# A change to a kernel

A Trainium2 kernel in Tile. Each change is traced through the code before it is run; then its result is given, and at the end why.

## The inputs

From the reference program:

~~~python
D_MODEL = 1024
BATCH = 1
SEQ = 256
DEPTH = 2
GRID_W = 64
CTX_LEN = 256
N_BRANCH = 3
MIX_W = 512
SHORT_CONV = 4
DN_H = 4
DN_DK = 128
DN_DV = MIX_W // DN_H
DN_W = DN_H * DN_DK
DN_CHUNK = 64
LRU_W = MIX_W
LRU_G = 8
LRU_BS = LRU_W // LRU_G
LRU_C = 8.0
DA_H = 4
DA_D = 64
DA_DV = MIX_W // DA_H
DA_QW = DA_H * 2 * DA_D
ATTN_BLOCK = 128
ROPE_BASE = 10000.0
ROPE_NF = DA_D // 4
D_FF = -(-8 * D_MODEL // (3 * 256)) * 256
SPLIT = (DN_W, DN_W, DN_H * DN_DV, DN_H * DN_DV, 2 * DN_H, 2 * DN_H, LRU_W, LRU_W, DA_QW, DA_QW, DA_H * DA_DV, N_BRANCH * D_MODEL)
IN_COLS = sum(SPLIT)
kernel_name = 'hybrid_gdn_rglru_diffattn_prefix_dit'
_first_inputs = setup_inputs
_narrow_inputs = setup_inputs
~~~

The reference program's inputs, by name, type and shape:

~~~text
x: float32 [1, 256, 1024]
c: float32 [1, 1024]
ctx: float32 [1, 256, 1024]
c_ctx: float32 [1024]
w_mod: float32 [2, 1024, 6144]
b_mod: float32 [2, 6144]
norm_mix: float32 [2, 1024]
norm_ffn: float32 [2, 1024]
w_in: float32 [2, 1024, 7696]
dn_conv: float32 [2, 4, 1536]
dn_a_log: float32 [2, 2, 4]
dn_dt_bias: float32 [2, 2, 4]
dn_norm: float32 [2, 128]
lru_conv_w: float32 [2, 4, 512]
lru_conv_b: float32 [2, 512]
lru_wa: float32 [2, 2, 8, 64, 64]
lru_ba: float32 [2, 2, 512]
lru_wi: float32 [2, 2, 8, 64, 64]
lru_bi: float32 [2, 2, 512]
lru_lambda: float32 [2, 2, 512]
da_lambda: float32 [2, 4, 64]
da_norm: float32 [2, 128]
w_branch: float32 [2, 3, 512, 1024]
w_out: float32 [2, 1024, 1024]
w_ffn_gate: float32 [2, 1024, 2816]
w_ffn_up: float32 [2, 1024, 2816]
w_ffn_down: float32 [2, 2816, 1024]
norm_final: float32 [1024]
~~~

## The kernel

This version passes the check below. Parts that the changes do not touch are left out, as marked.

~~~python
import math
from contextlib import ExitStack
import numpy as np
import concourse.bass as bass
import concourse.tile as tile
from concourse import mybir
F32 = mybir.dt.float32
F32R = mybir.dt.float32r
F16 = mybir.dt.float16
AF = mybir.ActivationFunctionType
ALU = mybir.AluOpType
AX = mybir.AxisListType
# ... lines 13 to 29 stand in the diff
D = 1024
T = 512
H = 4
FF = 2816
NF = FF // 128
LEVELS = (1, 2, 4, 8, 16, 32)
CTX, LAT, ALL = slice(0, 256), slice(256, 512), slice(0, 512)
_V = {}
_n = 0
for _name, _w in (("nm", 8), ("nf", 8), ("bm", 48), ("dcw", 48), ("lcw", 16), ("lcb", 4), ("lba", 8), ("lbi", 8),
                  ("lam", 8), ("dnn", 1), ("dan", 1), ("dtb", 1), ("alog", 1)):
# ... lines 41 to 48 left out
def _consts():
# ... lines 50 to 60 left out
    c[:, 512:768] = np.sin(ang) * np.where((p % 32) < 16, -1.0, 1.0)[:, None]
    for d in range(2):
        for n, b in enumerate(LEVELS):
# ... lines 64 to 78 left out
def _layout(x, c, ctx, c_ctx, w_mod, b_mod, norm_mix, norm_ffn, w_in, dn_conv, dn_a_log, dn_dt_bias, dn_norm,
# ... lines 80 to 88 left out
    a["wmod"] = w_mod
# ... lines 90 to 92 left out
    for l in range(L):
        def put(name, val):
            vec[:, l * NVL + _V[name]:][:, :val.shape[1]] = val
        put("nm", fm(norm_mix[l]))
        put("nf", fm(norm_ffn[l]))
        put("bm", fm(b_mod[l]))
# ... lines 99 to 122 left out
    a["dal"] = np.ascontiguousarray(da_lambda.reshape(L, 1, 256))
    gw = np.zeros((L, 128, 2, 2, 4, 128), np.float32)
    for n, w in enumerate((lru_wa, lru_wi)):
# ... lines 126 to 128 left out
    a["gw"] = gw.reshape(L, 128, 2048)
    w = np.zeros((L, NW, 128, 8, 128), np.float32)
    def cols(m):
        n = m.shape[1] // 128
        return m.reshape(-1, 128, n, 128).transpose(2, 1, 0, 3)
    for l in range(L):
# ... lines 135 to 140 left out
        for at, c0, n in ((W_K, 512, 4), (W_Q, 0, 4), (W_V, 1024, 4), (W_LX, 2064, 4), (W_DQ, 3088, 4), (W_DK, 3600, 4),
                          (W_DV, 4112, 4), (W_Z, 1536, 4), (W_LY, 2576, 4), (W_G, 4624, 24)):
            w[l, at:at + n] = cols(wi[:, c0:c0 + n * 128])
# ... lines 144 to 148 left out
        dn = np.zeros((8, 128, 24, 128), np.float32)
        dn[:, :, :NF] = cols(w_ffn_down[l])
        w[l, W_DN:W_DN + 24] = dn.reshape(8, 128, 3, 8, 128).transpose(0, 2, 1, 3, 4).reshape(24, 128, 8, 128)
    a["w"] = w.reshape(L, NW, 128, 1024)
    return a
def build(tc, I, out, dbg=None):
    nc = tc.nc
    V, S, G, PE, SP = nc.vector, nc.scalar, nc.gpsimd, nc.tensor, nc.sync
    es = ExitStack()
    def pool(name, bufs=1, **k):
# ... lines 159 to 166 left out
    def nm(s):
        uid[0] += 1
        return f"{s}_{uid[0]}"
# ... lines 170 to 173 left out
    def psum(**n):
        if banks:
            banks.pop("exit")()
        p = tc.tile_pool(name=nm("pp"), bufs=1, space=PSUM, reuse_waits="tile")
        banks.update(pool=p.__enter__(), exit=lambda: p.__exit__(None, None, None), n=n)
    def bank(tag="dn", dt=F32):
        return banks["pool"].tile([128, 512], dt, tag=tag, name=nm(tag), bufs=banks["n"][tag])
# ... lines 181 to 188 left out
    psum(mm=2, pg=2, dn=3, md=1)
    cst = cp.tile([128, NF32], F32, name="cst")
    vec = cp.tile([128, NV], F32, name="vec")
    s_act = cp.tile([128, 8, 32], F32, name="s_act")
    ident = cst[:, 0:128]
    ones = cst[:, 128:256]
# ... lines 195 to 199 left out
    def vc(l, name, j=0, n=1):
        o = l * NVL + _V[name] + j
        return vec[:, o:o + n]
# ... lines 203 to 205 left out
    HALVES = (slice(0, 64), slice(64, 128))
    how = {"hi": [S], "lo": [V]}
    def slab(l, n, a=0, b=8, early=300):
        k = slice(a, b)
# ... lines 210 to 212 left out
        with tc.high_priority(offset=early) if early else ExitStack():
            SP.dma_start(r32[:, k], I["w"][l, n].rearrange("p (k c) -> p k c", k=8)[:, k])
        with tc.high_priority(offset=400):
            eh, el = [e.pop(0) for e in how.values()]
            (eh.copy if eh is S else eh.tensor_copy)(hi[:, k], r32[:, k])
            el.tensor_tensor(lo[:, k], in0=r32[:, k], in1=hi.bitcast(F32)[:, k], op=ALU.subtract)
            how["hi"].append(eh)
            how["lo"].append(el)
        return hi, lo
    def gemm(ps, w, ks, xs, tk, first=True, last=True):
        hi, lo = w
        n = len(ks)
        for i, k in enumerate(ks):
            xh, xl = xs[i]
            PE.matmul(ps, lhsT=hi[:, k], rhs=xh[:, tk], start=first and i == 0, stop=False)
            PE.matmul(ps, lhsT=hi[:, k], rhs=xl[:, tk], start=False, stop=False)
            PE.matmul(ps, lhsT=lo[:, k], rhs=xh[:, tk], start=False, stop=last and i == n - 1)
    def split(y, hi, lo, eng=None):
        S.copy(hi, y)
        (eng or G).tensor_tensor(lo, in0=y, in1=hi.bitcast(F32), op=ALU.subtract)
        return hi, lo
# ... lines 234 to 274 stand in the diff
            self.acc = p.tile([128, 512], F32, tag="nacc", name=nm("nacc"), bufs=1)
            tc.keep_in_program_order(S.preload_act_table_set("sqrt_and_others"))
        def add(self, k, hk, tk):
            if k == 0:
                S.activation(self.acc[:, tk], hk[:, tk], AF.Square)
                return
            sq = self.p.tile([128, 512], F32, tag=self.sq, name=nm("nsq"), bufs=self.nsq)
            S.activation(sq[:, tk], hk[:, tk], AF.Square)
            V.tensor_tensor(self.acc[:, tk], in0=self.acc[:, tk], in1=sq[:, tk], op=ALU.add)
        def root(self, tk):
            n = (tk.stop - tk.start) // 128
            ps = bank()
            for c in range(n):
                o = tk.start + c * 128
                PE.matmul(ps[:, c:c + 1], lhsT=self.acc[:, o:o + 128], rhs=ones[:, 0:1], start=True, stop=True)
# ... lines 290 to 293 left out
        def close(self, tk):
            r = self.root(tk)
            n = r.shape[1]
            dg = self.p.tile([128, 512], F32, tag=self.rs, name=nm("dg"), bufs=self.nrs)
            V.tensor_tensor(dg.rearrange("p (c t) -> p c t", t=128)[:, :n], in0=ident.unsqueeze(1).to_broadcast([128, n, 128]),
                            in1=r.unsqueeze(2).to_broadcast([128, n, 128]), op=ALU.mult)
            ps = bank()
            PE.matmul(ps[:, tk], lhsT=ones, rhs=dg[:, :128 * n], start=True, stop=True)
            rs = self.p.tile([128, 512], F32, tag=self.rs, name=nm("nrs"), bufs=self.nrs)
            S.copy(rs[:, tk], ps[:, tk])
            return rs, ps
    def new_u():
        return [[up.tile([128, 512], F32R, tag=t, name=nm(t)) for t in ("uh", "ul")] for _ in range(8)]
    def modulate(u, h, rs, l, which, tk, p, tag="nt", bufs=4, ks=range(8)):
        for k in ks:
            t = p.tile([128, 512], F32, tag=tag, name=nm("nt"), bufs=bufs)
            hi, lo = u[k]
            for sl, i in ((CTX, 1), (LAT, 0)):
                if tk in (ALL, sl):
                    a = amod[l][which][:, k, i:i + 1]
                    b = modT[l][:, which * 24 + k, i:i + 1]
                    if k % 2 == 0:
                        V.scalar_tensor_tensor(t[:, sl], in0=h[k][:, sl], scalar=a, in1=rs[:, sl], op0=ALU.mult, op1=ALU.mult)
                        S.activation(hi[:, sl], t[:, sl], AF.Identity, bias=b)
                        V.scalar_tensor_tensor(lo[:, sl], in0=t[:, sl], scalar=b, in1=hi.bitcast(F32)[:, sl], op0=ALU.add,
                                               op1=ALU.subtract)
                    else:
                        G.tensor_tensor(t[:, sl], in0=h[k][:, sl], in1=rs[:, sl], op=ALU.mult)
# ... lines 322 to 341 stand in the diff
            for ps, w in ws:
                gemm(ps[:, tk], w, range(8), u, tk)
        return u, {n: w[0] for (n, _), w in zip(first, ws)}
    FIRST = ((W_AB, "mm"), (W_K, "pg"))
    hd = dp.tile([128, 8, 512], F32, name="hd")
    lvd = dp.tile([128, 2 * len(LEVELS) * 64], F16, name="lvd")
    def new_h():
        t = [hp.tile([128, 4, 512], F32, tag="h", name=nm("h")) for _ in range(2)]
        return [t[k // 4][:, k % 4] for k in range(8)]
    sp, done_sp = scope("st")
    s_in = sp.tile([128, 8, 32], F32, name="s_in")
# ... lines 353 to 355 left out
    first = ("mm", "mm", "pg", "pg", "md", "dn")[:NFIRST]
    nfst = len(first)
    pre = {n: bank(b) for n, b in enumerate(first)}
    for k in range(8):
        SP.dma_start(h[k], I["hin"][:, k])
        nn.add(k, h[k], ALL)
    SP.dma_start(cst[:, 0:256], I["cst"][:, 0:256])
    SP.dma_start(s_in, I["cc"])
    SP.dma_start(vec, I["vec"])
    S.activation(s_act, s_in, AF.Tanh, scale=0.5)
    V.scalar_tensor_tensor(s_act, in0=s_act, scalar=1.0, in1=s_in, op0=ALU.add, op1=ALU.mult)
    V.tensor_scalar(s_act, in0=s_act, scalar1=0.5, scalar2=None, op0=ALU.mult)
    V.tensor_copy(id16, ident)
    V.tensor_scalar(neg16, in0=ident, scalar1=-1.0, scalar2=None, op0=ALU.mult)
    for r in HALVES:
        V.tensor_copy(idh[r], ident[r, r])
    rs, _ = nn.close(ALL)
    def quarter(i):
        mod_unit(0, i, "dn", sp, MB)
        mod_unit(0, 4 + i, "dn", sp, MB)
        w32 = sp.tile([128, nfst, 2, 128], F32, tag="w32", name=nm("w32"), bufs=2)
        SP.dma_start(w32, I["w"][0, 0:nfst].rearrange("n p (k c) -> p n k c", k=8)[:, :, 2 * i:2 * i + 2])
        modulate(u, h, rs, 0, 0, ALL, sp, bufs=8, ks=range(2 * i, 2 * i + 2))
        return w32
    w32 = quarter(0)
    for i in range(4):
        whi, wlo = [sp.tile([128, nfst, 2, 128], F32R, tag=t, name=nm(t), bufs=2) for t in ("whi", "wlo")]
        for n in range(nfst):
            S.copy(whi[:, n], w32[:, n])
            V.tensor_tensor(wlo[:, n], in0=w32[:, n], in1=whi.bitcast(F32)[:, n], op=ALU.subtract)
        if i < 3:
            w32 = quarter(i + 1)
        for n, ps in pre.items():
# ... lines 389 to 398 stand in the diff
        TK = slice(512 - W, 512)
        O = slice(0, W)
        lam0 = 0.8 - 0.6 * math.exp(-0.3 * l)
        for k in range(8):
            tap(f"u{l}", u[k][0].bitcast(F32))
        mp, done_mp = scope("mix")
        oacc = mp.tile([128, 4, W], F32, name=nm("oacc"))
        fp, done_fp = scope("fil")
        xq, done_x = scope("cv")
        def f4(w=512, dtype=F32):
            return fp.tile([128, 4, 512], dtype, tag="f4", name=nm("f"), bufs=3)[:, :, :w]
        def v2(t):
            return t[:, :, :256], t[:, :, 256:]
        rot = ["mm"]
        def proj(n, tk, tag=None):
            if n in pre:
                return pre.pop(n)
            if tag is None:
                tag = rot[0]
                rot.append(rot.pop(0))
            ps = bank(tag)
# ... lines 420 to 422 left out
        def rstd4(x, w, scale, bias, lnc, p):
            sq = p.tile([128, 4, 512], F32, tag="r4", name=nm("sq"), bufs=1)[:, :, :w]
            S.activation(sq, x, AF.Square)
            ps = bank()
            with tc.high_priority(offset=60):
                for j in range(4):
                    PE.matmul(ps[32 * j:32 * j + 32, :w], lhsT=ones[:, 0:32], rhs=sq[:, j], start=True, stop=True,
                              tile_position=(0, 32 * j))
# ... lines 431 to 435 left out
            SP.dma_start(rd[:, :w], rs[0:128:32])
            r4 = p.tile([128, 4, 512], F32, tag="r4", name=nm("r4"), bufs=1)[:, :, :w]
            SP.dma_start(r4, rd[:, :w].partition_broadcast(128))
# ... lines 439 to 442 left out
        V.tensor_scalar(dnw, in0=vc(l, "dnn"), scalar1=0.5, scalar2=None, op0=ALU.mult)
        V.tensor_scalar(daw, in0=vc(l, "dan"), scalar1=1.0 - lam0, scalar2=None, op0=ALU.mult)
        V.tensor_scalar(hba, in0=vc(l, "lba", 0, 8), scalar1=0.5, scalar2=None, op0=ALU.mult)
        V.tensor_scalar(hbi, in0=vc(l, "lbi", 0, 8), scalar1=0.5, scalar2=None, op0=ALU.mult)
# ... lines 447 to 457 left out
        dn, done_dn = scope("dn")
        pa, done_pa = scope("pa")
        WT = 520
        def tt(tag, w=512):
            return pa.tile([128, WT], F32, tag=tag, name=nm(tag), bufs={"ta": 2, "tb": 3, "tc": 2}[tag])[:, :w]
        def dt(tag, bufs, dtype=F32):
            return dn.tile([128, 4, 128], dtype, tag=tag, name=nm(tag), bufs=bufs)
        def conv(ps, w, bias, y):
            n = ps.shape[1] // 256
# ... lines 467 to 471 left out
            S.copy(xp[:, :, 1:257], pv)
# ... lines 473 to 479 left out
        rot[:] = ["mm", "pg"]
# ... lines 481 to 483 left out
        V.tensor_scalar(spx, in0=ab, scalar1=cc("sgn"), scalar2=vc(l, "dtb"), op0=ALU.mult, op1=ALU.add)
        later = []
        def flush(keep=0):
            while len(later) > keep:
                later.pop(0)()
        def qkv(n, j, tk, s4, i):
            w = tk.stop - tk.start
            p = proj(n, tk)
            flush(KEEP)
            y, th = tt("ta", w), tt("tb", w)
            conv(p, vc(l, "dcw", 4 * j, 4), None, y)
            S.activation(th, y, AF.Tanh, scale=0.5)
            V.scalar_tensor_tensor(s4[:, i], in0=th, scalar=1.0, in1=y, op0=ALU.add, op1=ALU.mult)
        def l2(s, w, lnc):
            r4 = rstd4(s, w, 0.25, cc("eps6"), lnc, pa)
            for j in range(4):
# ... lines 500 to 516 stand in the diff
        gr = tt("tc", WT)
        softplus(spa, [tt("ta", WT), tt("tb", WT), tt("tb", WT), gr])
        V.tensor_scalar(sp4, in0=spa[:, 512:], scalar1=-4.0, scalar2=None, op0=ALU.mult)
        gr = gr[:, :512]
        V.tensor_scalar(spx, in0=spx, scalar1=nal, scalar2=None, op0=ALU.mult)
        S.copy(gr, spx)
        rmask = tt("tb")
        G.memset(rmask, 1.0)
        G.memset(rmask[0:32, 0:512:128], 0.0)
        G.memset(rmask[32:64, 127:512:128], 0.0)
        V.tensor_tensor_scan(gr[0:4], data0=rmask[0:4], data1=spx[0:4], initial=0.0, op0=ALU.mult, op1=ALU.add)
        V.tensor_tensor_scan(gr[32:36, ::-1], data0=rmask[32:36, ::-1], data1=spx[32:36, ::-1], initial=0.0,
# ... lines 529 to 532 left out
        bcol = dn.tile([128, 4, 2, 4], F32, name=nm("bcol"))
        ecol = dn.tile([128, 4, 2, 4], F32, name=nm("ecol"))
        def columns():
            pt = v4(bank())
            for c in range(4):
                PE.transpose(pt[:, c], gr[:, c * 128:(c + 1) * 128], ident)
            colt = v4(tt("tb"))
            S.copy(colt, pt)
# ... lines 541 to 544 left out
        later.append(columns)
        lv = dn.tile([128, 2, nlv, 64], F16, name=nm("lv"))
        lvv = lv.rearrange("p d n c -> p (d n c)")
        if l == 0:
            for o in range(0, 2 * nlv * 64, 384):
                t = tt("tb", 384)
                SP.dma_start(t, I["cst"][:, NF32 + o:NF32 + o + 384])
                S.copy(lvv[:, o:o + 384], t)
            SP.dma_start(lvd, lvv)
        else:
            SP.dma_start(lvv, lvd)
# ... lines 556 to 565 stand in the diff
        def to_tokens(j):
            pt = v4(bank())
            for c in range(4):
                PE.transpose(pt[:, c], sv[:, j, c * 128:(c + 1) * 128], ident)
            S.activation(vt[:, :, j], pt, AF.Copy, scale=0.5)
        gg = [[{}, {}] for _ in range(4)]
        def spans(c):
            return slice(c * 128, (c + 1) * 128), slice(c * 128 - TK.start, (c + 1) * 128 - TK.start)
        def decay(c, d, rg, er):
            g = gg[c][d]
            end = 127 if d == 0 else 0
            S.dma_start(rg, gd[4 * d:4 * d + 4, spans(c)[0]].partition_broadcast(128))
            sc = dn.tile([128, 4, 2], F32, tag="sc", name=nm("sc"), bufs=8)
# ... lines 579 to 583 left out
        def between(c, d, db):
            g = gg[c][d]
            rg = g["rg"]
            G.affine_select(rg, in_=rg, pattern=[[0, 4], [1 - 2 * d, 128]], base=0, channel_multiplier=2 * d - 1,
                            compare_op=ALU.is_ge, fill=-1e30)
# ... lines 589 to 591 left out
        lx, dq, dk = f4(), f4(), f4()
        qkv(W_V, 8, ALL, sv, 0)
        later.append(lambda: to_tokens(0))
# ... lines 595 to 597 left out
        for j in range(1, 4):
            qkv(W_V + j, 8 + j, ALL, sv, j)
            later.append(lambda j=j: to_tokens(j))
        slots = []
        if not full:
# ... lines 603 to 605 left out
        for j in range(2):
            p = proj(W_LX + j, ALL)
            flush(1 - j)
            conv(p, vc(l, "lcw", 4 * j, 4), vc(l, "lcb", j), lx[:, j])
# ... lines 610 to 614 left out
        rot[:] = ["mm"]
        done_pa()
        pa, done_pa = scope("pc")
        psum(mm=2, pg=1, dn=5)
        LAST = ((0, 3), (1, 2))
        NG, NI = 4, 2
        def ct(tag, bufs, dtype=F32):
            return pa.tile([128, 4, 128], dtype, tag=tag, name=nm(tag), bufs=bufs)
        def prep(c):
            tk, tq = spans(c)
            need_o = full or c >= 2
            for d in range(2):
                g = gg[c][d]
                if c > 0:
                    decay(c, d, v4(tt("ta")), v4(tt("tb")))
                    yield
# ... lines 631 to 635 left out
                yield
            pk = v4(bank("pg"))
            for j in range(4):
                PE.matmul(pk[:, j], lhsT=kn[:, j, tk], rhs=kn[:, j, tk], start=True, stop=True)
            cb = pa.tile([128, 2, 4, 128], F32, tag="c0", name=nm("c0"), bufs=1)
            gg[c][0]["cb"] = cb
            for d in range(2):
# ... lines 643 to 645 left out
                G.affine_select(g["c0"], in_=g["c0"], pattern=[[0, 4], [-1, 128]], base=0, channel_multiplier=1,
                                compare_op=ALU.not_equal, fill=1.0)
                yield
            if need_o:
                pq = v4(bank("pg"))
                for j in range(4):
                    PE.matmul(pq[:, j], lhsT=kn[:, j, tk], rhs=qn[:, j, tq], start=True, stop=True)
# ... lines 653 to 656 left out
                yield
            pt = v4(bank("pg"))
            for j in range(4):
                PE.transpose(pt[:, j], kn[:, j, tk], ident)
            for d in range(2):
                if (d, c) not in LAST:
                    g = gg[c][d]
                    g["ko"] = ct("ko", NG)
                    for j in range(4):
                        S.activation(g["ko"][:, j], pt[:, j], AF.Copy, scale=g["sc"][:, j, 1:2])
            yield
        def mm4(lhs, rhs):
            p = v4(bank())
            for j in range(4):
                PE.matmul(p[:, j], lhsT=lhs[:, j], rhs=rhs[:, j], start=True, stop=True)
            return p
        def turn(y):
            p = v4(bank("dn", F16))
            for j in range(4):
                PE.transpose(p[:, j], y[:, j], id16)
            return p
        def mmh(p, lhs, rhs, ds=(0, 1)):
            for d in ds:
                for j in range(4):
                    for n, r in enumerate(HALVES):
                        PE.matmul(p[r, d, j], lhsT=lhs[r, d, j], rhs=rhs[r, d, j], start=True, stop=True,
                                  tile_position=(64 * n, 64 * n))
        def both():
            return bank().rearrange("p (d j c) -> p d j c", d=2, j=4)
        def ch(tag, bufs=1, n=2):
            return pa.tile([128, n, 4, 64], F16, tag=tag, name=nm(tag), bufs=bufs)
        idj = idh.unsqueeze(1).to_broadcast([128, 8, 64])
        def m8(t):
            return t.rearrange("p d j c -> p (d j) c")
        yf = pa.tile([128, 2, 4, 128], F16, name=nm("yf"))
        for d in range(2):
            G.memset(yf[HALVES[1 - d], d, :, HALVES[d]], 0.0)
        def invert(c):
            cb = gg[c][0]["cb"]
            cd = ch("cd")
            for n, r in enumerate(HALVES):
                (V.tensor_copy, S.copy)[n](cd[r], cb[r, :, :, r])
            m = pa.tile([128, 2, nlv, 4, 64], F16, tag="am", name=nm("am"), bufs=1)
            for d in range(2):
                V.tensor_tensor(m[:, d], in0=cd[:, d:d + 1].to_broadcast([128, nlv, 4, 64]),
                                in1=lv[:, d].unsqueeze(2).to_broadcast([128, nlv, 4, 64]), op=ALU.mult)
            y = m[:, :, 0]
            yield
            p = both()
            for d in range(2):
                for j in range(4):
                    for n, r in enumerate(HALVES):
                        PE.matmul(p[r, d, j], lhsT=y[r, d, j], rhs=idh[r], start=True, stop=True,
                                  tile_position=(64 * n, 64 * n))
            x = ch("x16", 2)
            S.copy(x, p)
            co = ch("co", 1, 1)[:, 0]
            for d in range(2):
                S.copy(co[HALVES[d]], cb[HALVES[d], d, :, HALVES[1 - d]])
            yield
            for n in range(1, nlv):
# ... lines 718 to 721 left out
                yield
                if n < nlv - 1:
# ... lines 724 to 727 left out
                    S.copy(x, px)
                    S.copy(y, py)
                else:
                    px, py = both()[:, 0], both()
                    for d in range(2):
                        r = HALVES[d]
                        for j in range(4):
                            PE.matmul(px[r, j], lhsT=y[r, d, j], rhs=t1[r, d, j], start=True, stop=True,
                                      tile_position=(64 * d, 64 * d))
                    mmh(py, t1, y)
                    x = ch("x16", 2)[:, 0]
                    S.copy(x, px)
                    for i, r in enumerate(HALVES):
                        (V.tensor_copy, S.copy)[i](yf[r, :, :, r], py[r])
                yield
            p = both()[:, 0]
            for d in range(2):
                A, B = HALVES[d], HALVES[1 - d]
                for j in range(4):
                    PE.matmul(p[B, j], lhsT=co[A, j], rhs=x[A, j], start=True, stop=True, tile_position=(A.start, B.start))
            t1 = ch("t16")[:, 0]
            S.activation(t1, p, AF.Copy, scale=-1.0)
            yield
            p = both()[:, 0]
            for d in range(2):
                A, B = HALVES[d], HALVES[1 - d]
                for j in range(4):
                    PE.matmul(p[A, j], lhsT=t1[B, j], rhs=yf[B, d, j, B], start=True, stop=True,
                              tile_position=(B.start, A.start))
            for d in range(2):
                S.copy(yf[HALVES[d], d, :, HALVES[1 - d]], p[HALVES[d]])
            yield
            parts = [[v4(m[:, d, o:o + 2].rearrange("p n j c -> p (n j c)")) for o in (0, 2, 4)] for d in range(2)]
            x0 = []
            for d in range(2):
                x0.append(ct("x32", NI))
                S.copy(x0[d], turn(yf[:, d]))
            yield
            for d in range(2):
                r, rl, z = parts[d]
                p = v4(bank())
                for j in range(4):
                    PE.matmul(p[:, j], lhsT=cb[:, d, j], rhs=x0[d][:, j], start=True, stop=False)
                    PE.matmul(p[:, j], lhsT=neg16, rhs=id16, start=False, stop=True)
                S.activation(r, p, AF.Copy, scale=-256.0)
                V.scalar_tensor_tensor(rl, in0=p, scalar=-256.0, in1=r, op0=ALU.mult, op1=ALU.subtract)
            yield
            for d in range(2):
                r, rl, z = parts[d]
                S.activation(z, mm4(r, yf[:, d]), AF.Copy, scale=1.0 / 256)
            yield
            for d in range(2):
                r, rl, z = parts[d]
                p = v4(bank())
                for j in range(4):
                    for i, (f, t) in enumerate(((r, yf[:, d]), (rl, yf[:, d]), (r, z))):
                        PE.matmul(p[:, j], lhsT=f[:, j], rhs=t[:, j], start=i == 0, stop=i == 2)
# ... lines 785 to 787 left out
            yield
        st = [None, None]
        done = set()
        def scan(d, *cs):
            for c in cs:
# ... lines 793 to 797 left out
                else:
# ... lines 799 to 803 left out
                    yield
                w = v4(tt("tb"))
                S.copy(w, mm4(g["y"], r))
                yield
                if (d, c) not in LAST:
                    pn = mm4(g["ko"], w)
                if full or c >= 2:
                    po = v4(bank())
                    for j in range(4):
                        PE.matmul(po[:, j], lhsT=w[:, j], rhs=g["qk"][:, j], start=True, stop=s is None)
                        if s is not None:
                            PE.matmul(po[:, j], lhsT=s[:, j], rhs=g["qs"][:, j], start=False, stop=True)
                if (d, c) not in LAST:
                    if s is None:
                        st[d] = s = ct(f"s{d}", 1)
                        S.copy(s, pn)
# ... lines 820 to 823 left out
                yield
                if full or c >= 2:
                    if c in done:
                        V.tensor_tensor(oacc[:, :, tq], in0=po, in1=oacc[:, :, tq], op=ALU.add)
                    else:
                        S.copy(oacc[:, :, tq], po)
                        done.add(c)
                yield
        def together(*gens):
            gens = list(gens)
            while gens:
                for g in list(gens):
                    try:
                        next(g)
# ... lines 838 to 847 left out
        def rope(ps, t):
            w = ps.shape[1]
            if w == 512:
                S.copy(t[:, CTX], ps[:, CTX])
            ps, t = ps[:, w - 256:], t[:, w - 256:]
            r1, r2 = [xq.tile([128, 256], F32, tag=f"ro{i}", name=nm("ro")) for i in range(2)]
            S.copy(r1, ps)
# ... lines 855 to 859 left out
        for j in range(2, 4):
            conv(proj(W_LX + j, ALL), vc(l, "lcw", 4 * j, 4), vc(l, "lcb", j), lx[:, j])
            tap(f"lx{l}", lx[:, j])
        for at, t4, tk in ((W_DQ, dq, TK), (W_DK, dk, ALL)):
            for j in range(4):
                rope(proj(at + j, tk), t4[:, j])
# ... lines 866 to 870 left out
        for i, t in enumerate(slots):
            early[divmod(i, 3)] = gate(*divmod(i, 3), t)
        psum(mm=2, pp=2, dn=2)
# ... lines 874 to 877 left out
        def gates(m):
            res = []
            for n in range(3):
                if (m, n) in early:
                    res.append(early[m, n])
                    continue
                res.append(gate(m, n, gp.tile([128, W], F32, tag="gt", name=nm("gt"), bufs=10 if full else 24 - EARLY)))
            return res
        cq, done_c = scope("c")
        def ct(tag, bufs, w=512):
            return cq.tile([128, w], F32, tag=tag, name=nm(tag), bufs=bufs)
        r4 = rstd4(oacc, W, 1.0 / 128, cc("eps6"), None, cq)
        V.scalar_tensor_tensor(oacc, in0=oacc, scalar=dnw, in1=r4, op0=ALU.mult, op1=ALU.mult)
        how.update(hi=[V], lo=[V])
        rot[:] = ["mm"]
        hs = gp.tile([128, 4, 512], F32, name=nm("hs"))
        def lru(d):
            gw = cq.tile([128, 2, 4, 128], F32, tag="gw", name=nm("gw"), bufs=1)
            SP.dma_start(gw, I["gw"][l].rearrange("p (n d j c) -> p n d j c", n=2, d=2, j=4)[:, :, d])
            a, b = [hp.tile([128, 4, 512], F32, tag="h", name=nm("lab")) for _ in range(2)]
            for j in range(4):
                e = d * 4 + j
                p = pair()
                for t, n, hb in ((a, 0, hba), (b, 1, hbi)):
                    PE.matmul(p[:, n], lhsT=gw[:, n, j], rhs=lx[:, j], start=True, stop=True)
# ... lines 903 to 907 left out
            q = cq.tile([128, 4, 512], F32, tag="r4", name=nm("lq"), bufs=1)
            V.tensor_tensor(q, in0=a, in1=a, op=ALU.mult)
            V.tensor_scalar(q, in0=q, scalar1=-1.0, scalar2=1.0, op0=ALU.mult, op1=ALU.add)
            S.activation(q, q, AF.Ln, bias=cc("tiny"))
            S.activation(q, q, AF.Exp, scale=0.5, bias=cc("lnh"))
            V.tensor_tensor(b, in0=b, in1=q, op=ALU.mult)
            for j in range(4):
                if d == 0:
                    V.tensor_tensor_scan(hs[:, j], data0=a[:, j], data1=b[:, j], initial=0.0, op0=ALU.mult, op1=ALU.add)
                    continue
                ho = ct("ho", 1)
                V.tensor_tensor_scan(ho[:, 255::-1], data0=a[:, j, 255::-1], data1=b[:, j, 255::-1], initial=0.0,
                                     op0=ALU.mult, op1=ALU.add)
# ... lines 921 to 933 stand in the diff
        ls = ct("ls", 1, 4)
        dv4 = da.rearrange("p (a b c) -> p a b c", a=2, b=2)
        V.tensor_tensor(lm.rearrange("p (a c) -> p a c", a=2), in0=dv4[:, :, 0], in1=dv4[:, :, 1], op=ALU.mult)
        V.tensor_reduce(ls[:, 0:2], in_=lm.rearrange("p (a c) -> p a c", a=2), op=ALU.add, axis=AX.X)
        S.activation(ls[:, 0:2], ls[:, 0:2], AF.Exp)
        V.tensor_tensor(ls[:, 2:3], in0=ls[:, 1:2], in1=ls[:, 0:1], op=ALU.subtract)
        nlam = ls[:, 3:4]
        V.tensor_scalar(nlam, in0=ls[:, 2:3], scalar1=-lam0, scalar2=None, op0=ALU.add)
        dvt = []
        for j in range(4):
            t = ct("dv", 1)
            S.copy(t, proj(W_DV + j, ALL))
            pt = v4(bank())
            for c in range(4):
                PE.transpose(pt[:, c], t[:, c * 128:(c + 1) * 128], ident)
            t = v4(ct("dvt", 4))
            S.copy(t, pt)
            dvt.append(t)
        scale = 64 ** -0.5
        def unit(j, qt, o):
            nk = 2 if qt < 2 else 4
            keys = slice(0, nk * 128)
            tq = slice(qt * 128 - TK.start, (qt + 1) * 128 - TK.start)
            s12 = pair()
            mx = cq.tile([128, 2], F32, tag="mx", name=nm("mx"), bufs=3)
            sm2 = cq.tile([128, 4], F32, tag="sm2", name=nm("sm2"), bufs=3)
            with tc.high_priority(offset=60):
                for i in range(2):
                    r = slice(64 * i, 64 * i + 64)
                    PE.matmul(s12[:, i, keys], lhsT=dq[r, j, tq], rhs=dk[r, j, keys], start=True, stop=True,
                              tile_position=(64 * i, 0))
            V.tensor_reduce(mx, in_=s12[:, :, keys], op=ALU.max, axis=AX.X)
            V.tensor_scalar(mx, in0=mx, scalar1=-scale, scalar2=None, op0=ALU.mult)
            pe = []
            for i in range(2):
# ... lines 969 to 971 left out
                pe.append(e)
# ... lines 973 to 976 left out
                                   op0=ALU.mult, op1=ALU.add)
            pt = v4(bank())
            for b in range(nk):
                PE.transpose(pt[:, b], pe[0][:, b * 128:(b + 1) * 128], ident)
            t = v4(ct("pT", 2))
            S.copy(t[:, :nk], pt[:, :nk])
            po = bank()
            for b in range(nk):
                PE.matmul(po[:, 0:128], lhsT=dvt[j][:, b], rhs=t[:, b], start=b == 0, stop=b == nk - 1)
            V.tensor_copy(o[:, tq], po[:, 0:128])
        o4 = cq.tile([128, 4, W], F32, name=nm("o4"))
# ... lines 988 to 994 stand in the diff
            tap(f"yc{l}", o4[:, j])
        yh, yl = (f4(W, F32R), f4(W, F32R)) if full else v2(f4(512, F32R))
        split(o4, yh, yl)
        yc = [(yh[:, j], yl[:, j]) for j in range(4)]
        ahead = 3 if full else 8
        gt = {m: gates(m) for m in range(ahead)}
# ... lines 1001 to 1006 stand in the diff
        for j in range(4):
            ps = proj(W_Z + j, TK)
            zs = ct("zs", 1)[:, O]
            S.activation(zs, ps, AF.Tanh, scale=0.5)
            V.scalar_tensor_tensor(zs, in0=zs, scalar=1.0, in1=ps, op0=ALU.add, op1=ALU.mult)
            V.tensor_tensor(zs, in0=zs, in1=oacc[:, j], op=ALU.mult)
            tap(f"ya{l}", zs)
            ya.append(split(zs, *[cq.tile([128, 512], F32R, tag="ya", name=nm("ya"), bufs=8)[:, O] for _ in range(2)]))
        yh, yl = [hp.tile([128, 4, 512], F32R, tag="h", name=nm("yb")) for _ in range(2)]
        for j in range(4):
            ps = proj(W_LY + j, TK)
            ge = ct("zs", 1)[:, O]
            S.activation(ge, ps, AF.Gelu_apprx_tanh)
# ... lines 1020 to 1025 stand in the diff
            for n, y in enumerate((ya, yb, yc)):
                w = slab(l, W_BR + 3 * q + n)
                for i in range(2):
                    m = 2 * q + i
                    ps = bank(("mm", "dn")[i])[:, O]
                    gemm(ps, w, range(4 * i, 4 * i + 4), y, O)
                    t = ct("macc", 2)[:, O] if n == 0 else ct("zs", 1)[:, O]
                    V.scalar_tensor_tensor(t, in0=gt[m][n], scalar=1.0, in1=ps, op0=ALU.add, op1=ALU.mult)
                    if n == 0:
                        acc[i] = t
                    else:
# ... lines 1037 to 1042 stand in the diff
            for sl, i in ((CTX, 1), (LAT, 0)):
                if tk in (ALL, sl):
                    V.scalar_tensor_tensor(t[:, sl], in0=ps[:, sl], scalar=gmod[l][g][:, k, i:i + 1], in1=old[:, sl],
                                           op0=ALU.mult, op1=ALU.add)
        h = new_h()
        nn = Norm(cq, sq="zs", rs="macc", nsq=1, nrs=2)
        def mix_out(m, tk):
            w = slab(l, W_OUT + m)
            old = cq.tile([128, 512], F32, tag="old", name=nm("old"), bufs=2)
            SP.dma_start(old[:, tk], (I["hin"] if l == 0 else hd)[:, m, tk])
            ps = bank(("mm", "dn")[m % 2])
            gemm(ps[:, tk], w, range(8), mg, slice(tk.start - TK.start, tk.stop - TK.start))
            residual(ps, m, 0, old, h[m], tk)
            nn.add(m, h[m], tk)
        tks = (CTX, LAT) if full else (LAT,)
        late = 3 if full else 0
        for m in range(8 - late):
            mix_out(m, TK)
        def last(tk):
            how["lo"] = [G] if tk == CTX else [V]
            for m in range(8 - late, 8):
                mix_out(m, tk)
            how["lo"] = [V]
        u, pre = by_halves(last, h, nn, l, 1, tks, cq, ((W_FF, "mm"), (W_FF + 1, "dn")), "ya", 8)
        for m in range(8):
            tap(f"hm{l}", h[m])
        how["lo"] = [V]
        done_c()
        done_g()
# ... lines 1072 to 1077 stand in the diff
                proj(W_FF + 2 * f + i, TK, ("mm", "dn")[i]) for i in range(2)]
            t = fp.tile([128, W], F32, tag="ft", name=nm("ft"), bufs=3)
            S.activation(t, pg, AF.Tanh, scale=0.5)
# ... lines 1081 to 1088 stand in the diff
            for i, n in enumerate((8, 8, NF - 16)):
                gemm(ps[:, tk], slab(l, W_DN + 3 * m + i, 0, n), range(n), hid[8 * i:8 * i + n],
                     slice(tk.start - TK.start, tk.stop - TK.start), i == 0, i == 2)
            residual(ps, m, 1, h[m], h[m], tk)
            nn.add(m, h[m], tk)
            if l == 0 and tk != CTX:
                SP.dma_start(hd[:, m, LAT], h[m][:, LAT])
        late = 2 if full else 0
# ... lines 1097 to 1102 stand in the diff
            for m in range(8 - late, 8):
                ffn_out(m, tk)
        if l == 0:
            u, pre = by_halves(last, h, nn, 1, 0, tks, fp, FIRST)
        else:
            rs, ps = nn.close(LAT)
            for k in YO:
                if k in YG:
                    G.tensor_tensor(y[:, k], in0=y[:, k], in1=rs[:, LAT], op=ALU.mult)
                else:
                    V.scalar_tensor_tensor(y[:, k], in0=h[k][:, LAT], scalar=cc("nfin", 8)[:, k:k + 1], in1=ps[:, LAT],
                                           op0=ALU.mult, op1=ALU.mult)
                (S if k in YG else SP).dma_start(out[:, k], y[:, k])
# ... lines 1116 to 1120 left out
_INS = [("hin", (128, 8, 512)), ("cc", (128, 8, 32)), ("wmod", (L, D, 6 * D)), ("vec", (128, NV)), ("cst", (128, NK)),
        ("dal", (L, 1, 256)), ("gw", (L, 128, 2048)), ("w", (L, NW, 128, 1024))]
_OUT = (128, 8, 256)
def kernel(**inputs):
# ... lines 1125 to 1132 left out
    r = _run(nc, [{f"in_{n}": np.ascontiguousarray(a[n]) for n, _ in _INS}], core_ids=[0])
    y = np.asarray(r.results[0]["out"])
    return np.ascontiguousarray(y.transpose(2, 1, 0).reshape(1, 256, D))
~~~

## The check

Each version is built for the chip and then run in the instruction-level simulator with its race detector on. The run must end, and the outputs must be finite and agree with the reference within bounds. A version can fail by a data race, a semaphore race, a deadlock, NaN or inf, wrong values, a read of memory that it has not written, or a refusal by the build. The simulator fills memory that was never written with NaN and refuses most reads of bytes that still belong to an earlier tile. Tile gives a tile its slot at its first write; tiles of one tag take their slots in the order in which the code first writes them, while other ready work may be reordered; a deadlock over slots is found when the kernel is built.

## Change 1, to the kernel above

~~~diff
--- before.py
+++ after.py
@@ -13,17 +13,10 @@
 PSUM = bass.MemoryType.PSUM
 DRAM = bass.MemoryType.DRAM
 L = 2
-L0MODS = 10
-AMODS = 14
-FM = 2
 KEEP = 0
 YG = (0, 1, 2)
 YO = (3, 0, 4, 5, 1, 6, 7, 2)
-TMODS = 4
-FILL = ((1, 1, 2), (1, 1, 3), (0, 1, 3), (0, 1, 1))
 EARLY = 6
-L1MODS = 14
-WA = 4
 NFIRST = 5
 MB = 6
 MW = 256
@@ -234,41 +227,79 @@
     modT = [cp.tile([128, 48, 2], F32, name=f"modT{l}") for l in range(L)]
     amod = [[cp.tile([128, 8, 2], F32, name=f"am{l}{j}") for j in range(2)] for l in range(L)]
     gmod = [[cp.tile([128, 8, 2], F32, name=f"gm{l}{j}") for j in range(2)] for l in range(L)]
-    def after(ins, first):
-        tc.add_manual_dep(ins.ins, first.ins.name, mybir.DependencyInfo(mybir.DependencyClass.Sync, mybir.DependencyReason.DATA))
-    def mod_load(l, q, p, bufs, n=8, w=MW, wtag="wm"):
-        ts = []
-        for k in range(0, 8, n):
-            ts.append(p.tile([128, n, w], F32, tag=wtag, name=nm("wm"), bufs=bufs))
-            last = SP.dma_start(ts[-1], I["wmod"][l, k * 128:(k + n) * 128, q * w:(q + 1) * w].rearrange("(a p) c -> p a c", p=128))
-        return ts, last
-    def mod_unit(l, q, tag, p, bufs, n=8, w=MW, wtag="wm", etag="mev", ts=None):
-        nb = w // 128
-        ts, last = ts or mod_load(l, q, p, bufs, n, w, wtag)
-        ps = bank(tag)[:, :w]
+    def mod_out(l, q, src, nv):
+        nb = MW // 128
+        o = modT[l][:, q * nb:(q + 1) * nb, 0:nv]
+        V.tensor_tensor(o, in0=src, in1=vc(l, "bm", q * nb, nb).unsqueeze(2).to_broadcast([128, nb, nv]), op=ALU.add)
+        c, k = q * nb // 8, slice(q * nb % 8, q * nb % 8 + nb)
+        i = c // 3
+        if c % 3 == 1:
+            V.scalar_tensor_tensor(amod[l][i][:, k, 0:nv], in0=o, scalar=1.0, op0=ALU.add, op1=ALU.mult,
+                                   in1=vc(l, ("nm", "nf")[i], k.start, nb).unsqueeze(2).to_broadcast([128, nb, nv]))
+        if c % 3 == 2:
+            V.tensor_scalar(gmod[l][i][:, k, 0:nv], in0=o, scalar1=0.5, scalar2=None, op0=ALU.mult)
+    def mod_turn(ps, ev, tag):
+        S.copy(ev, ps)
+        pt = bank(tag)[:, :MW].rearrange("p (b f) -> p b f", f=128)
+        for b in range(MW // 128):
+            PE.transpose(pt[:, b], ev[:, b * 128:(b + 1) * 128], ident)
+        return pt.rearrange("p b (g r) -> p b r g", r=32)
+    def mod_unit(l, q, tag, p, bufs):
+        wm = p.tile([128, 8, MW], F32, tag="wm", name=nm("wm"), bufs=bufs)
+        SP.dma_start(wm, I["wmod"][l, :, q * MW:(q + 1) * MW].rearrange("(a p) c -> p a c", p=128))
+        ps = bank(tag)[:, :MW]
         with tc.high_priority(offset=60):
             for k in range(8):
                 j = 32 * (k % 4)
-                mm = PE.matmul(ps[j:j + 32], lhsT=s_act[:, k], rhs=ts[k // n][:, k % n], start=k < 4, stop=k >= 4,
-                               tile_position=(0, j))
-                if k == 0 and n < 8:
-                    after(mm, last)
-        ev = p.tile([128, 512], F32, tag=etag, name=nm("mev"), bufs=1)[:, :w] if etag != "mev" else \
-            p.tile([128, w], F32, tag=etag, name=nm("mev"), bufs=1)
-        S.copy(ev, ps)
-        pt = bank(tag)[:, :w].rearrange("p (b f) -> p b f", f=128)
-        for b in range(nb):
-            PE.transpose(pt[:, b], ev[:, b * 128:(b + 1) * 128], ident)
-        o = modT[l][:, q * nb:(q + 1) * nb]
-        V.tensor_reduce(o, in_=pt.rearrange("p b (g r) -> p b r g", r=32)[:, :, 0:2], op=ALU.add, axis=AX.X)
-        V.tensor_tensor(o, in0=o, in1=vc(l, "bm", q * nb, nb).unsqueeze(2).to_broadcast([128, nb, 2]), op=ALU.add)
-        c, k = q * nb // 8, slice(q * nb % 8, q * nb % 8 + nb)
-        i = c // 3
-        if c % 3 == 1:
-            V.scalar_tensor_tensor(amod[l][i][:, k], in0=o, scalar=1.0, op0=ALU.add, op1=ALU.mult,
-                                   in1=vc(l, ("nm", "nf")[i], k.start, nb).unsqueeze(2).to_broadcast([128, nb, 2]))
-        if c % 3 == 2:
-            V.tensor_scalar(gmod[l][i][:, k], in0=o, scalar1=0.5, scalar2=None, op0=ALU.mult)
+                PE.matmul(ps[j:j + 32], lhsT=s_act[:, k], rhs=wm[:, k], start=k < 4, stop=k >= 4, tile_position=(0, j))
+        pt = mod_turn(ps, p.tile([128, MW], F32, tag="mev", name=nm("mev"), bufs=1), tag)
+        r = p.tile([128, MW // 128, 2], F32, tag="mr", name=nm("mr"), bufs=2)
+        V.tensor_reduce(r, in_=pt[:, :, 0:2], op=ALU.add, axis=AX.X)
+        mod_out(l, q, r, 2)
+    def mod_steps(groups, tag, accs, wm):
+        n = wm[0].shape[1]
+        parts = [(l, q, nv, k) for g in groups for l, q, nv in g for k in range(0, 8, n)]
+        def load(i):
+            if i < len(parts):
+                l, q, _, k = parts[i]
+                SP.dma_start(wm[i % len(wm)], I["wmod"][l, k * 128:(k + n) * 128, q * MW:(q + 1) * MW].rearrange(
+                    "(a p) c -> p a c", p=128))
+        for i in range(len(wm)):
+            load(i)
+        i = 0
+        for a, g in enumerate(groups):
+            acc = accs[a % len(accs)]
+            at = 0
+            for l, q, nv in g:
+                for k0 in range(0, 8, n):
+                    for k in range(k0, k0 + n):
+                        for v in range(nv):
+                            x, t, c = wm[i % len(wm)][:, k - k0], acc[:, at + v], s_act[:, k, v:v + 1]
+                            if k == 0:
+                                V.tensor_scalar(t, in0=x, scalar1=c, scalar2=None, op0=ALU.mult)
+                            else:
+                                V.scalar_tensor_tensor(t, in0=x, scalar=c, in1=t, op0=ALU.mult, op1=ALU.add)
+                    load(i + len(wm))
+                    i += 1
+                    yield
+                at += nv
+            ps = bank(tag)[:, :MW]
+            with tc.high_priority(offset=60):
+                for j in range(4):
+                    PE.matmul(ps[32 * j:32 * j + 32], lhsT=ones[:, 0:32], rhs=acc[:, j], start=True, stop=True,
+                              tile_position=(0, 32 * j))
+            pt = mod_turn(ps, acc[:, 0], tag)
+            at = 0
+            for l, q, nv in g:
+                mod_out(l, q, pt[:, :, 0, at:at + nv], nv)
+                at += nv
+            yield
+    MODS = [[(0, q, 2), (0, q + 1, 2)] for q in range(8, 24, 2)]
+    MODS += [[(1, q, 2), (1, q + 1, 2)] for q in range(0, 8, 2)]
+    MODS += [[(1, q + i, 1) for i in range(4)] for q in range(8, 24, 4)]
+    def take(gen, n=1):
+        for _ in range(n):
+            next(gen, None)
     class Norm:
         def __init__(self, p, sq="nsq", rs="nrs", nsq=2, nrs=2):
             self.p, self.sq, self.rs, self.nsq, self.nrs = p, sq, rs, nsq, nrs
@@ -322,20 +353,11 @@
                         V.tensor_scalar(t[:, sl], in0=t[:, sl], scalar1=a, scalar2=b, op0=ALU.mult, op1=ALU.add)
                         S.copy(hi[:, sl], t[:, sl])
                         G.tensor_tensor(lo[:, sl], in0=t[:, sl], in1=hi.bitcast(F32)[:, sl], op=ALU.subtract)
-    def fill(l, which, tk, i, p):
-        if (l, which, (tk == LAT) * 2 + i) in FILL:
-            for _ in range(2):
-                if (l, which) == (0, 1):
-                    next_mod((2, 0), "md", p, 8, 2, MW, "ya", "zs")
-                else:
-                    next_mod((2, 0), "md", p, 2 if which else 1)
     def by_halves(work, h, nn, l, which, tks, p, first, tag="nt", bufs=4):
         u = new_u()
         for tk in tks:
             work(tk)
-            fill(l, which, tk, 0, p)
             rs, _ = nn.close(tk)
-            fill(l, which, tk, 1, p)
             modulate(u, h, rs, l, which, tk, p, tag, bufs)
         ws = [(bank(b), slab(l, n)) for n, b in first]
         for tk in tks:
@@ -389,10 +411,6 @@
             gemm(ps, (whi[:, n], wlo[:, n]), range(2), u[2 * i:2 * i + 2], ALL, first=i == 0, last=i == 3)
     SP.dma_start(cst[:, 256:NF32], I["cst"][:, 256:NF32])
     done_sp()
-    mods = [(l, q) for l in range(L) for q in range(24)][8:]
-    def next_mod(upto, *where):
-        if mods and mods[0] < upto:
-            mod_unit(*mods.pop(0), *where)
     for l in range(L):
         full = l == 0
         W = 512 if full else 256
@@ -500,17 +518,8 @@
                 V.tensor_tensor(s[:, j], in0=s[:, j], in1=r4[:, j], op=ALU.mult)
         kn = hp.tile([128, 4, 512], F32, tag="h", name=nm("kn"))
         qn = hp.tile([128, 4, 512], F32, tag="h", name=nm("qn"))[:, :, O]
-        upto = [min(mods[0][0] * 24 + mods[0][1] + AMODS, 24) if l == 0 else 48 - TMODS]
-        ahead = []
-        def mods0():
-            for _ in range(len(ahead)):
-                mod_unit(*ahead[0][0], "md", pa, WA, ts=ahead.pop(0)[1])
-            for _ in range(2):
-                if mods and mods[0] < divmod(upto[0], 24):
-                    ahead.append((mods[0], mod_load(*mods.pop(0), pa, WA)))
         for j in range(4):
             qkv(W_K + j, 4 + j, ALL, kn, j)
-            mods0()
         V.tensor_scalar(spa[:, 512:], in0=vc(l, "lam", 0, 8), scalar1=-1.0, scalar2=None, op0=ALU.mult)
         S.activation(nal, vc(l, "alog"), AF.Exp)
         V.tensor_scalar(nal, in0=nal, scalar1=-1.0, scalar2=None, op0=ALU.mult)
@@ -556,10 +565,7 @@
         later.append(lambda: l2(kn, 512, cc("lnh")))
         for j in range(4):
             qkv(W_Q + j, j, TK, qn, j)
-            mods0()
         later.append(lambda: l2(qn, W, cc("lnq")))
-        while ahead:
-            mods0()
         sv = pa.tile([128, 4, 512], F32, name=nm("sv"))
         vt = dn.tile([128, 4, 4, 128], F32, name=nm("vtok"))
         vtok = [vt[:, c] for c in range(4)]
@@ -921,13 +927,14 @@
                 V.tensor_tensor_scan(ho[:, :255:-1], data0=a[:, j, :255:-1], data1=b[:, j, :255:-1],
                                      initial=ho[:, 0:1], op0=ALU.mult, op1=ALU.add)
                 V.tensor_tensor(hs[:, j, TK], in0=hs[:, j, TK], in1=ho[:, TK], op=ALU.add)
-        def more_mods():
-            if l == 0:
-                next_mod((1, L0MODS), "dn", cq, 1)
+        mods = iter(())
+        if full:
+            t = [cq.tile([128, 4, MW], F32, tag=t, name=nm(t), bufs=b) for t, b in (("mac", 1), ("mwm", 2), ("mwm", 2))]
+            mods = mod_steps(MODS[:3], "dn", t[:1], t[1:])
         lru(0)
-        more_mods()
+        take(mods)
         lru(1)
-        more_mods()
+        take(mods)
         da = ct("da", 1, 256)
         S.dma_start(da, I["dal"][l].partition_broadcast(128))
         lm = ct("lm", 1, 128)
@@ -988,7 +995,7 @@
         for j in range(4):
             for qt in ((0, 1, 2, 3) if full else (2, 3)):
                 unit(j, qt, o4[:, j])
-                more_mods()
+                take(mods)
         r4 = rstd4(o4, W, 1.0 / 128, cc("eps5"), None, cq)
         V.scalar_tensor_tensor(o4, in0=o4, scalar=daw, in1=r4, op0=ALU.mult, op1=ALU.mult)
         for j in range(4):
@@ -1001,6 +1008,10 @@
         done_c()
         psum(mm=2, pg=2, dn=3, md=1)
         cq, done_c = scope("m")
+        mods = iter(())
+        if full:
+            t = f4().rearrange("p a c -> p (a c)").rearrange("p (a c) -> p a c", c=MW)
+            mods = mod_steps(MODS[3:6], "md", [t[:, 0:4]], [t[:, 4:6], t[:, 6:8]])
         how.update(hi=[S], lo=[V])
         rot[:] = ["mm", "dn", "pg"]
         ya, yb = [], []
@@ -1020,6 +1031,7 @@
             V.tensor_tensor(ge, in0=hs[:, j, TK], in1=ge, op=ALU.mult)
             tap(f"yb{l}", ge)
             yb.append(split(ge, yh[:, j, O], yl[:, j, O]))
+            take(mods)
         mg = []
         for q in range(4):
             acc = [None, None]
@@ -1037,6 +1049,7 @@
                         V.tensor_tensor(acc[i], in0=acc[i], in1=t, op=ALU.add)
             for i in range(2):
                 mg.append(split(acc[i], *[cq.tile([128, W], F32R, tag="mg", name=nm("mg"), bufs=16) for _ in range(2)]))
+                take(mods, 2)
             for m in range(len(gt), min(8, 2 * q + 2 + ahead)):
                 gt[m] = gates(m)
         def residual(ps, k, g, old, t, tk=TK):
@@ -1072,6 +1085,11 @@
         done_fp()
         done_mp()
         fp, done_f = scope("f")
+        mods = iter(())
+        if full:
+            mods = mod_steps(MODS[6:], "md", [fp.tile([128, 4, MW], F32, tag="mac", name=nm("mac"), bufs=2) for _ in range(2)],
+                             [fp.tile([128, 512], F32, tag="nt", name=nm("mwm"), bufs=4).rearrange("p (a c) -> p a c", c=MW)
+                              for _ in range(4)])
         hid = []
         for f in range(NF):
             pg, pu = [ps[:, TK] for ps in pre.values()] if f == 0 else [
@@ -1081,8 +1099,7 @@
             V.scalar_tensor_tensor(t, in0=t, scalar=1.0, in1=pg, op0=ALU.add, op1=ALU.mult)
             V.tensor_tensor(t, in0=t, in1=pu, op=ALU.mult)
             hid.append(split(t, *[fp.tile([128, W], F32R, tag="hid", name=nm("hid"), bufs=2 * NF) for _ in range(2)]))
-            if l == 0 and f % FM == FM - 1:
-                next_mod((1, 24 - L1MODS), "md", fp, 1)
+            take(mods, 4)
         nn = Norm(fp)
         def ffn_out(m, tk):
             ps = bank(("mm", "dn")[m % 2])
@@ -1097,6 +1114,7 @@
         y = None if full else fp.tile([128, 8, 256], F32, name="y")
         for m in range(8 - late):
             ffn_out(m, TK)
+            take(mods, 6)
             if not full and m in YG:
                 V.tensor_scalar(y[:, m], in0=h[m][:, LAT], scalar1=cc("nfin", 8)[:, m:m + 1], scalar2=None, op0=ALU.mult)
         def last(tk):
~~~

### Trace

1. The hunks, in order.
- Constants `L0MODS`, `AMODS`, `FM`, `TMODS`, `FILL`, `L1MODS`, `WA` are removed.
- `after` and `mod_load` go; `mod_unit` is split into `mod_out` and `mod_turn` and gains tag `mr`. New are the generator `mod_steps`, the list `MODS` and `take`. These write `modT`, `amod`, `gmod`.
- `fill` and its calls in `by_halves` go.
- `mods`, `next_mod`, `mods0` and its calls in the q/k loops go.
- Attention phase: `mod_steps(MODS[:3], "dn", ...)` on tags `mac`, `mwm` in `cq`, with `take(mods)` after each `lru` and each `unit`.
- Merge phase: `mod_steps(MODS[3:6], "md", ...)` on one `f4()` tile, with takes in the `yb` and `mg` loops.
- FFN phase: `mod_steps(MODS[6:], "md", ...)` on `mac` (bufs 2) and four `nt` tiles in `fp`, with `take(mods, 4)` and `take(mods, 6)`.

2. Contents of `MODS`. `range(8, 24, 2)` gives 8 groups (indices 0 to 7: layer 0, q pairs 8/9 to 22/23). `range(0, 8, 2)` gives 4 groups (8 to 11: layer 1, q 0 to 7). `range(8, 24, 4)` gives 4 groups (12 to 15: layer 1, q 8 to 23, nv=1). With nb = 2, `c = q*2//8`:
- q 8–11: c=2, `gmod[l][0]`
- q 12–15: c=3, FFN shift, `modT` columns 24–31
- q 16–19: c=4, `amod[l][1]`
- q 20–23: c=5, `gmod[l][1]`

3. Attention phase: do the takes finish `MODS[:3]`? `wm[0].shape[1]` is 4, so each unit has 2 parts and yields twice. A group yields 4 times plus once after `mod_out`, 15 yields for three groups. Takes in layer 0: 2 after `lru`, plus 4×4 = 16 after `unit`, 18 in all. The 15th `next` runs the last `mod_out`. q 8–13 are written before `residual(ps, m, 0, ...)` in `mix_out` reads `gmod[0][0]`, so this phase is covered.

4. Merge phase: do the takes finish `MODS[3:6]`? `wm = [t[:, 4:6], t[:, 6:8]]` gives n = 2, so 4 parts per unit. A group yields 8 times plus 1, so three groups need 27 `next` calls. Takes: the `yb` loop gives 4×1 = 4, and the `mg` loop gives 4 q × 2 i × `take(mods, 2)` = 16, total 20. By hand:
- Calls 1–9 finish group 3 (q 14, 15; `modT[0]` columns 28–31).
- Calls 10–18 finish group 4 (q 16, 17). `k = slice(32 % 8, 2)` and `slice(34 % 8, 4)` write `amod[0][1][:, 0:4]`.
- Calls 19 and 20 run only k 0–3 of q 18 into `acc`.
The `mod_out` for q 18 and 19 is never traced. Those calls would write `modT[0][:, 36:40]` and `amod[0][1][:, 4:6]`, `[:, 6:8]`. Is there a later take on this generator? `mix_out`, `last` and `by_halves` are printed and contain none, the diff adds none elsewhere, and `mods = iter(())` in scope "f" drops the generator.

5. Who reads those bytes? `by_halves(last, h, nn, l, 1, tks, cq, ...)` calls `modulate(u, h, rs, l, which, tk, ...)` with which = 1 and `ks=range(8)`. There `a = amod[l][which][:, k, i:i + 1]`. At k = 4, `V.scalar_tensor_tensor(t[:, sl], in0=h[k][:, sl], scalar=a, ...)` reads `amod[0][1][:, 4, 1:2]` for CTX. The tile `am01` has its slot, because group 4 wrote columns 0–3. The only writer of `amod` is `mod_out`, and the prologue's `mod_unit(0, i)`, `mod_unit(0, 4 + i)` cover only q 0–7, which is `amod[0][0]`. Columns 4–7 of `amod[0][1]` are therefore never written, on any schedule. The shift `b = modT[0][:, 24 + k]` is complete (q 12–15). The tile sits in the constant pool `cp` beside `cst` and `vec`, so its bytes most likely had no earlier owner. Never-written memory holds NaN in the simulator. `u[4..7]` becomes NaN, and `gemm(ps[:, tk], w, range(8), u, tk)` spreads it into every FFN column of layer 0. If the bytes had belonged to an earlier tile, the read would be refused instead; how `cp` is created is left out.

6. FFN phase count. The tiles are [128, 512] viewed as c=256, so n = 2. Groups 6–11 take 9 calls each (54). Groups 12–15 have 4 units × 4 parts + 1 = 17 each (68), 122 in all. Takes: 22×4 = 88, plus `range(8 - late)` with late = 2, 6×6 = 36, total 124. Groups 6 and 7 (`gmod[0][1]`) finish at call 18, before `ffn_out`. This generator completes.

7. Can the four `nt` tiles in `fp` deadlock? They take all 4 slots of `bufs=4`. `by_halves(last, h, nn, 1, 0, tks, fp, FIRST)` asks for `nt` afterwards. The last reads of the `wm` tiles are traced inside the `ffn_out` loop and depend on DMAs, `s_act`, the `mac` accumulators and the `md` bank, so they release first. The extra `f4()` tile takes one of 3 slots beside `yh`, `yl`. It waits for the oldest holder (one of `lx`, `dq`, `dk`), whose readers `lru` and `unit` come earlier, so no cycle forms.

8. Arithmetic of `mod_steps`. `acc[:, at + v]` sums `wm[p, k, c] * s_act[p, k, v]` over k, and `ones[:, 0:32]` sums over partitions into quadrant j, each with `start=True`. The Trainium skill, page "PSUM — Partial Sum Buffer", states that groups in different quadrants of one bank are independent. After `mod_turn`, `pt` is "p b r g", and `pt[:, :, 0, at:at + nv]` picks quadrants `at` onward, matching the accumulators. `S.copy(ev, ps)` into `acc[:, 0]` follows the matmuls reading it through Tile's tracked dependency. Each new vector op has at most one PSUM input, and all inputs start at partition 0.

9. nv = 1 for layer 1, q 8–23: only index 0 is written. In layer 1, `residual` and `modulate(which=1)` run with LAT only, where `(LAT, 0)` selects index 0, so index 1 is never read. Layer 1's first `modulate` uses both indices, and groups 8–11 give nv = 2.

10. Space. `cq` gains `mac` 4 KiB and `mwm` 8 KiB and loses `wm` 8 KiB and `mev` 1 KiB. Scope "f" gains 8 KiB of `mac` and loses 9 KiB. The total cannot be formed from the printed lines; the growth is about 3 KiB in one phase. Removed blocks carried only Tile-generated waits and the `after` edge, whose split-load case no longer exists.

11. Weighing. The certain fault is the merge-phase shortfall of 20 calls against 27, which leaves `amod[0][1][:, 4:8]` unwritten and read by the layer-0 FFN `modulate`. The expected symptom is NaN from never-written memory flowing through the FFN to the output. A refused read of unwritten memory is the second possibility, and a build refusal for space is a smaller one. The version is forecast to fail with NaN.

Verdict before the run: it produces NaN or inf (chance of passing: 2 in 100).

### Result

The version read memory that it had not written, or went out of bounds.

~~~text
RuntimeError: Attempt to read data for sbuf tensor am01_84 (id: 15) accessed memory that's uninitialized
~~~

## Trying a fix

Steps 4 and 5 found this: `am01_84` is `amod[0][1]`, named `am{l}{j}`, whose columns 4 to 7 lack a writer. The shortfall is 20 calls against 27; `take(mods, 3)` in the eight `mg` passes gives 4 + 24 = 28, before `by_halves` reads.

~~~diff
--- before.py
+++ after.py
@@ -1050,5 +1050,5 @@
             for i in range(2):
                 mg.append(split(acc[i], *[cq.tile([128, W], F32R, tag="mg", name=nm("mg"), bufs=16) for _ in range(2)]))
-                take(mods, 2)
+                take(mods, 3)
             for m in range(len(gt), min(8, 2 * q + 2 + ahead)):
                 gt[m] = gates(m)
~~~

Call 27 runs the `mod_out` of q 18 and 19, so all of `amod[0][1]` is written before the layer-0 FFN `modulate`; call 28 only ends the generator. The other phases count 18 against 15 and 124 against 122. No tile is added, so space is unchanged. The remaining risk is a fault in the FFN phase that the refused read hid, such as wrong values; a pass is likely. Chance of passing: 88 in 100.

The patched version passed the check.

The run confirms the count: 28 calls cover the 27, and the layer-0 FFN `modulate` no longer meets unwritten columns. The FFN phase, which the refused run did not complete, passed too. The patch cures the fault and keeps the change whole; it only traces the missing steps. The words "No tile is added" are not exact: call 27 takes two more tiles of tag `md` through `bank`, but in the one slot that the tag has, so space is unchanged. No other printed phase falls short. The patched version was not run on a chip.

## Why change 1 failed

A generator runs only as far as it is called, so a unit whose calls are not made is missing from the kernel on every schedule; Tile orders the accesses that are traced and supplies no write. The rule that decided the run is the message's own: a vector op's read of never-written SBUF bytes is refused. Before the change, the eight `mods0` calls of layer 0's q/k loops loaded and ran q 8 to 21, the eighth running the last two, so `amod[0][1]` was written in full and `while ahead` found nothing left there. By the code a chip would be harmed too (not run): the FFN scale for k = 4 to 7 would be whatever SBUF held there.

The trace in hindsight. Steps 4 and 5 found the shortfall and its reader, and the counts in steps 3, 4 and 6 hold on recount. Step 5 is false at "`u[4..7]` becomes NaN" and at the spread of NaN through `gemm`: the run stopped at the uninitialized read itself. Step 11's "expected symptom is NaN", and the verdict with it, repeat this; the refused read of unwritten memory was ranked only second. Step 5's guess that the bytes "most likely had no earlier owner" rested on the left-out creation of `cp`; the message calls them uninitialized and names no earlier owner. The doubts of step 10 over space and step 7 over slots are settled: the patched version built and ran. No second fault showed.

To carry over. When work moves into a generator advanced by fixed `take` counts, count its yields against the calls made before it is replaced, and check that every column it writes is traced before the first read. A scalar operand read from never-written columns of a partly written tile was refused here as uninitialized.
